# A change to a kernel

A Trainium2 kernel in raw Bass. Each change is traced through the code before it is run; then its result is given, and at the end why.

## The inputs

From the reference program:

~~~python
D_MODEL = 1024
BATCH = 1
SEQ = 256
DEPTH = 2
GRID_W = 64
CTX_LEN = 256
HEAD_DIM = 64
BRANCH_WIDTH = D_MODEL // 2
N_BRANCH = 4
DIFF_HEADS = BRANCH_WIDTH // (2 * HEAD_DIM)
NA_HEADS = BRANCH_WIDTH // HEAD_DIM
NA_KH = 8
NA_KW = 16
GQA_Q_HEADS = BRANCH_WIDTH // HEAD_DIM
GQA_KV_HEADS = 2
SWA_Q_HEADS = BRANCH_WIDTH // HEAD_DIM
SWA_KV_HEADS = 2
SWA_WINDOW = 128
Q_BLOCK = 128
D_FF = ((8 * D_MODEL // 3 + 255) // 256) * 256
FFN_RES_WEIGHT = 0.5
ROPE_THETA = 10000.0
NORM_EPS = 1e-6
N_MOD = 9
kernel_name = "hybrid_gated_branch_dit_block"
_drawn_inputs = setup_inputs
def setup_inputs(seed: int = 0) -> dict:
    key = jax.random.key(seed)
    ks = jax.random.split(key, 20)
    _, in_width = _segments()
    f32 = jnp.float32
    def w(k, shape, fan_in, mult=1.0):
        return jax.random.normal(k, shape, f32) * (mult * fan_in ** -0.5)
    def gain(k, shape):
        return 1.0 + 0.05 * jax.random.normal(k, shape, f32)
    return {
        "x": jax.random.normal(ks[0], (BATCH, SEQ, D_MODEL), f32),
        "c": jax.random.normal(ks[1], (BATCH, D_MODEL), f32),
        "ctx": jax.random.normal(ks[2], (BATCH, CTX_LEN, D_MODEL), f32),
        "c_ctx": jax.random.normal(ks[3], (D_MODEL,), f32),
        "w_mod": w(ks[4], (DEPTH, D_MODEL, N_MOD * D_MODEL), D_MODEL, 0.5),
        "b_mod": 0.02 * jax.random.normal(ks[5], (DEPTH, N_MOD * D_MODEL), f32),
        "norm_gain": gain(ks[6], (DEPTH, 6, D_MODEL)),
        "ffn_w_gate": w(ks[7], (DEPTH, 2, D_MODEL, D_FF), D_MODEL),
        "ffn_w_up": w(ks[8], (DEPTH, 2, D_MODEL, D_FF), D_MODEL),
        "ffn_w_down": w(ks[9], (DEPTH, 2, D_FF, D_MODEL), D_FF),
        "w_in": w(ks[10], (DEPTH, D_MODEL, in_width), D_MODEL),
        "w_branch": w(ks[11], (DEPTH, N_BRANCH, BRANCH_WIDTH, D_MODEL), BRANCH_WIDTH),
        "w_out": w(ks[12], (DEPTH, D_MODEL, D_MODEL), D_MODEL),
        "diff_lambda": 0.1 * jax.random.normal(ks[13], (DEPTH, 4, HEAD_DIM), f32),
        "diff_subln": gain(ks[14], (DEPTH, 2 * HEAD_DIM)),
        "na_bias": 0.1 * jax.random.normal(ks[15], (DEPTH, NA_HEADS, 2 * NA_KH - 1, 2 * NA_KW - 1), f32),
        "qk_norm": gain(ks[16], (DEPTH, 2, HEAD_DIM)),
        "sink": 0.5 * jax.random.normal(ks[17], (DEPTH, SWA_Q_HEADS), f32),
    }
def setup_inputs(seed=0):
    import zlib
    import numpy as np
    out = dict(_drawn_inputs(seed))
    spreads = {}
    factors = {'diff_lambda': 4.549,
     'diff_subln': 2.866,
     'na_bias': 32.311,
     'qk_norm': 8.0,
     'sink': 63.607}
    for name, (base, spread) in spreads.items():
        noise = np.random.default_rng([zlib.crc32(name.encode()), seed]).standard_normal(out[name].shape)
        drawn = base * np.exp(spread * noise) if base else spread * noise
        out[name] = jnp.asarray(drawn.astype(out[name].dtype))
    for name, factor in factors.items():
        out[name] = (out[name] * factor).astype(out[name].dtype)
    return out
~~~

## The kernel

This version passes the check below. Parts that the changes do not touch are left out, as marked.

~~~python
import math
from contextlib import ExitStack
import numpy as np
import concourse.bass as bass
from concourse import mybir
F32 = mybir.dt.float32
F32R = mybir.dt.float32r
ALU = mybir.AluOpType
ACT = mybir.ActivationFunctionType
AX = mybir.AxisListType
P = 128
D = 1024
DEPTH = 2
S_X = 256
S_C = 256
S_ALL = S_X + S_C
GRID_W = 64
HD = 64
KT = D // P
BW = D // 2
BT = BW // P
# ... lines 22 to 59 left out
    at, after = MOD_FIRST * KT, {}
# ... lines 61 to 76 left out
    at, starts = 0, {}
# ... lines 78 to 86 left out
        self.sem, self.base = sem, base
    def at(self, k):
        return self.base + k
# ... lines 90 to 92 left out
    def new(self, name, total):
        if name not in self.sems:
            self.sems[name] = self.ctx.enter_context(self.nc.semaphore(name))
            self.counts[name] = 0
        s = Signal(self.sems[name], self.counts[name])
        self.counts[name] += total
        return s
def past(k):
    return not isinstance(k, int) or k > 0
# ... lines 102 to 104 left out
def build(nc, tokens, small, cond, weights, mods, na_rows, h_kept, c_kept, out, stop=None):
    STARTS, N_UNITS = unit_starts()
    WIDTHS = [DOWN_K[u % 4] if name.startswith("down") else 8 for layer in range(DEPTH) for name, count in layer_units(layer) for u in range(count)]
    with ExitStack() as ctx:
# ... lines 109 to 113 left out
        KB = 1024
        at = 0
# ... lines 116 to 148 left out
        proj = place("proj", [12, S_ALL], F32, big - 16 * KB)
        at_mix = big + 8 * KB
        q_high = place("q_high", [BT, S_ALL], F32R, at_mix)
        q_low = place("q_low", [BT, S_ALL], F32R, at_mix + 8 * KB)
        q_all = place("q_all", [BT, S_ALL], F32, at_mix)
        k_all = place("k_all", [BT, S_ALL], F32, at_mix + 16 * KB)
# ... lines 155 to 160 left out
        prob = place("prob", [2, 2, S_ALL], F32, at_mix + 64 * KB)
        gate = place("gate", [KT, S_ALL], F32, at_mix + 72 * KB)
# ... lines 163 to 170 left out
        ps = ctx.enter_context(nc.psum_tensor("ps", [P, 8, 512], F32))
# ... lines 172 to 182 left out
        signals = Signals(nc, ctx)
# ... lines 184 to 213 left out
        def split_high(act, n):
            s, width = n % SLOTS, WIDTHS[n]
            act.wait_ge(landed[s].sem, (n // SLOTS + 1) * 16)
            act.activation(w_high[:, s, 0:width], raw[s][:, 0:width], ACT.Copy).then_inc(high_made.sem, 1)
        def split_low(dve, n):
            s, width = n % SLOTS, WIDTHS[n]
            dve.wait_ge(high_made.sem, n + 1)
            dve.tensor_tensor(w_low[s][:, 0:width], raw[s][:, 0:width],
                              w_high[:, s, 0:width], ALU.subtract).then_inc(low_made.sem, 1)
        def product_high(pe, n, n0, outs, x_high, x_low, first=True, before=None):
# ... lines 224 to 231 left out
        def product_low(pe, n, n0, outs, x_high, last=True):
# ... lines 233 to 238 left out
        def product(pe, n, n0, outs, x_high, x_low, first=True, last=True, before=None):
# ... lines 240 to 257 left out
        def mod_copy(act, g):
# ... lines 259 to 261 left out
            act.activation(mod_row[:, :], ps[:, mod_bank(g), 0:MOD_COLS], ACT.Copy).then_inc(mod_copied.sem, 1)
# ... lines 263 to 270 left out
        def mod_add(dve, g):
            dve.wait_ge(mod_turned.sem, g + 1)
            tiles = slice(KT * MOD_ORDER[g], KT * (MOD_ORDER[g] + 1))
            dve.tensor_tensor(mod[:, tiles].rearrange("p (j c) s -> p c j s", c=2), ps[:, 5, 0:2 * KT].rearrange("p (c j s) -> p c j s", c=2, s=2),
                              b_mod[:, tiles].rearrange("p (j c) s -> p c j s", c=2), ALU.add).then_inc(mod_added.sem, 1)
        def mod_tile(dve, q):
# ... lines 277 to 283 left out
            for s in range(2):
                done = dve.tensor_tensor_reduce(out=ps[:, 4 + 2 * s:6 + 2 * s].rearrange("p a b -> p (a b)"), in0=mod_raw[i % MOD_SLOTS][:, :], in1=c_all[:, s],
                                                scale=1.0, scalar=b_mod[:, tile, s:s + 1], op0=ALU.mult, op1=ALU.add,
# ... lines 287 to 304 left out
        class Modulation(Stage):
# ... lines 306 to 323 left out
            def scalar(self, act):
# ... lines 325 to 331 left out
                for l in range(DEPTH):
                    act.wait_ge(self.lam_steps.sem, self.lam_steps.at(5 * l + 3))
                    act.activation(lam[:, l, 2:4], lam[:, l, 0:2], ACT.Exp).then_inc(self.lam_exp.sem, 1)
# ... lines 335 to 339 left out
            def vector(self, dve):
                dve.wait_ge(loaded.sem, loaded.at(48))
                st = self.lam_steps
                for l in range(DEPTH):
# ... lines 344 to 346 left out
                    dve.tensor_tensor(prod, dl[:, :, 0], dl[:, :, 1], ALU.mult).then_inc(st.sem, 1)
                    dve.wait_ge(st.sem, st.at(5 * l + 1))
                    dve.tensor_reduce(lam[:, l, 0:2], prod, AX.X, ALU.add).then_inc(st.sem, 1)
                    dve.tensor_scalar(lam[:, l, 6:7], smv("subln", l, DEPTH), 1.0 - lam_init, None, ALU.mult).then_inc(st.sem, 1)
                    dve.wait_ge(self.lam_exp.sem, self.lam_exp.at(l + 1))
                    dve.tensor_tensor(lam[:, l, 4:5], lam[:, l, 3:4], lam[:, l, 2:3], ALU.subtract).then_inc(st.sem, 1)
                    dve.wait_ge(st.sem, st.at(5 * l + 4))
                    dve.tensor_scalar(lam[:, l, 5:6], lam[:, l, 4:5], -lam_init, None, ALU.add).then_inc(st.sem, 1)
# ... lines 355 to 363 left out
        def root(act, of, into, steps, scale):
            act.activation(into, of, ACT.Ln, scale=scale, bias=eps[:, 0:1]).then_inc(steps.sem, 1)
            act.wait_ge(steps.sem, steps.at(1))
            act.activation(into, into, ACT.Exp, scale=-0.5).then_inc(steps.sem, 1)
        class Norm(Stage):
# ... lines 369 to 393 left out
            def sums(self, pe):
# ... lines 395 to 414 left out
            def scalar(self, act):
# ... lines 416 to 425 left out
                for k in range(KT):
# ... lines 427 to 434 left out
                    act.activation(u_high[:, k, 0:T], sq[:, k % 2, 0:T], ACT.Copy).then_inc(self.high.sem, 1)
            def vector(self, dve):
# ... lines 437 to 443 left out
                def scale_y(k):
                    dve.tensor_tensor(y[:, k, 0:T], y[:, k, 0:T], r, ALU.mult).then_inc(self.y_scaled.sem, 1)
                def add_y(k):
                    dve.wait_ge(self.y_scaled.sem, self.y_scaled.at(k + 1))
                    dve.tensor_tensor(h[:, k, 0:T], h[:, k, 0:T], y[:, k, 0:T], ALU.add).then_inc(self.h_ready.sem, 1)
                def low(k):
                    dve.wait_ge(self.high.sem, self.high.at(k + 1))
                    dve.tensor_tensor(u_low[:, k, 0:T], sq[:, k % 2, 0:T], u_high[:, k, 0:T], ALU.subtract).then_inc(self.ready.sem, 1)
                if self.result:
                    dve.wait_ge(self.y_root.sem, self.y_root.at(2))
                    dve.wait_ge(self.summed.sem, self.summed.at(2))
                    dve.tensor_tensor(ssq[:, 0:T], ps[:, 2, 0:T], r, ALU.mult).then_inc(steps.sem, 1)
# ... lines 456 to 458 left out
                    dve.scalar_tensor_tensor(out=ssq[:, 0:T], in0=ps[:, 3, 0:T], scalar=2.0, in1=ssq[:, 0:T],
                                             op0=ALU.mult, op1=ALU.add).then_inc(steps.sem, 1)
                    dve.wait_ge(steps.sem, steps.at(2))
                    dve.tensor_tensor(ssq[:, 0:T], ssq[:, 0:T], r, ALU.mult).then_inc(steps.sem, 1)
                    dve.wait_ge(steps.sem, steps.at(3))
                    dve.tensor_tensor(power[:, 0:T], power[:, 0:T], ssq[:, 0:T], ALU.add).then_inc(steps.sem, 1)
# ... lines 465 to 471 left out
                for k in range(KT):
# ... lines 473 to 476 left out
                    dve.tensor_tensor(tmp[:, k % 2, 0:T], h[:, k, 0:T], R, ALU.mult).then_inc(self.scaled.sem, 1)
# ... lines 478 to 496 left out
        class Hidden(Stage):
# ... lines 498 to 549 left out
            def gated(self, dve, i, f, n):
# ... lines 551 to 555 left out
                dve.tensor_tensor(hid[:, f, 0:T], silu_g[:, f, 0:T], ps[:, 2 * f + 1, 0:T], ALU.mult).then_inc(self.steps.sem, 1)
# ... lines 557 to 561 left out
                dve.tensor_tensor(dst_l, hid[:, f, 0:T], dst_h, ALU.subtract).then_inc(self.ready.sem, 1)
        class Result(Stage):
# ... lines 564 to 603 left out
            def add(self, dve, m, b):
                T = self.T
                if m < KT - 1:
# ... lines 607 to 609 left out
                    else:
                        dve.wait_ge(self.squares.sem, self.squares.at(m))
                        dve.tensor_tensor(ssq[:, 0:T], ssq[:, 0:T], sq[:, b, 0:T], ALU.add).then_inc(self.squares.sem, 1)
# ... lines 613 to 615 left out
                dve.tensor_tensor(hy[:, b, 0:T] if m else cross[:, 0:T], y[:, m, 0:T], h[:, m, 0:T], ALU.mult).then_inc(self.crossed.sem, 1)
# ... lines 617 to 621 left out
                dve.tensor_tensor(energy[:, 0:T], energy[:, 0:T], sq_y[:, b, 0:T], ALU.add).then_inc(self.energies.sem, 1)
# ... lines 623 to 625 left out
                dve.tensor_tensor(cross[:, 0:T], cross[:, 0:T], hy[:, b, 0:T], ALU.add).then_inc(self.crosses.sem, 1)
        class Down(Result):
# ... lines 628 to 632 left out
            def rows(self, body):
# ... lines 634 to 677 left out
        class Residual(Stage):
# ... lines 679 to 690 left out
            def scalar(self, act):
                act.wait_ge(self.summed.sem, self.summed.at(1))
                root(act, ps[:, 7, 0:self.T], rstd[:, 0, 0:self.T], self.y_root, 1.0 / D)
            def vector(self, dve):
# ... lines 695 to 697 left out
                def scale_y(k):
                    dve.tensor_tensor(y[:, k, 0:T], y[:, k, 0:T], rstd[:, 0, 0:T], ALU.mult).then_inc(self.y_scaled.sem, 1)
                scale_y(0)
                for k in range(KT):
# ... lines 702 to 704 left out
                    dve.tensor_tensor(h[:, k, 0:T], h[:, k, 0:T], y[:, k, 0:T], ALU.add).then_inc(self.h_ready.sem, 1)
        class Branch(Stage):
            def __init__(self, layer, index, T, norm, before):
                self.l, self.index, self.b, self.T, self.norm, self.before = layer, index, BRANCHES[index], T, norm, before
# ... lines 709 to 714 stand in the diff
                self.prep += [(i, T, q_all[:, i]) for i in range(BT)]
                n = len(self.prep)
                self.steps = []
                for t in range(BT):
                    self.steps += [(t, q, 0, S_ALL) for q in (0, P)]
                    if T > S_X:
                        self.steps += [(t, q, S_X, S_C) for q in (S_X, S_X + P)]
                J = self.J = len(self.steps)
                NP = self.NP = J // 2
                follows = BRANCHES[index + 1] if index + 1 < len(BRANCHES) else None
                self.window = [("gate", m, T) for m in range(KT)]
                if follows:
                    self.window += [("proj", t, T if t < BT else S_ALL) for t in range(BT + 2 * N_K[follows])]
                self.n_window = STARTS[layer, b + "window"]
                self.n_mix = STARTS[layer, b + "mix"]
# ... lines 730 to 752 left out
                self.taken = signals.new("product_taken", len(self.window))
                self.v_turned = signals.new("v_turned", 4)
                self.v_zeroed = signals.new("v_zeroed", 1 if b == "C" else 0)
# ... lines 756 to 764 left out
                self.part_made = signals.new("qk_made", n)
                self.scored = signals.new("scores_ready", J)
                self.maxed = signals.new("row_max", J)
# ... lines 768 to 773 stand in the diff
                self.pt_made = signals.new("turned_probs_made", J)
                self.mixed = signals.new("values_mixed", NP)
                self.o_high = signals.new("branch_high_made", NP)
# ... lines 777 to 784 left out
                self.o_done = self.sub_squared if b == "A" else self.o_low
# ... lines 786 to 790 left out
            def carriers(self):
                keys, queries = list(range(self.nk)), list(range(self.nk, len(self.prep)))
                out, rotated = [], keys + queries if self.roped else []
                if self.before:
                    for c in range(BT):
                        turn = [i for i in rotated if min(i, BT - 1) == c] if self.b == "D" else []
# ... lines 797 to 799 left out
                    if self.b == "D":
                        rotated = []
                items = keys + queries
                n = self.ahead - (self.b == "C")
                for g in range(self.ahead):
                    turn = rotated[4 * g:4 * g + 4]
                    h = g - (self.b == "C")
                    out.append(("gate", g, turn, items[len(items) * h // n:len(items) * (h + 1) // n] if h >= 0 else []))
                return out
            def values(self, v, tt):
                if not self.padded:
# ... lines 811 to 816 stand in the diff
                return u if u < HEAD else 6 + u % 2
            def projection_width(self, u):
                return self.T if self.slots[u] < BT else S_ALL
            def first_projections(self, pe):
                n1 = STARTS[self.l, "Aproj"]
                self.norm.head(pe, [self.projection_bank(u) for u in range(HEAD)], self.projection_width(0))
                for u in range(self.tiles):
                    W, bank = self.projection_width(u), self.projection_bank(u)
                    if u < HEAD:
                        self.norm.head_low(pe, u, bank, W)
# ... lines 827 to 829 left out
                    product(pe, n1 + u, n1 + u, [(ps[:, bank, 0:W], [(k, k) for k in range(KT)])],
                            lambda k: u_high[:, k, 0:W], lambda k: u_low[:, k, 0:W])
# ... lines 832 to 843 stand in the diff
                    pe.wait_ge(self.projected.sem, self.projected.at(self.tiles))
                product_high(pe, n, n, outs, lambda k: u_high[:, k, 0:W], lambda k: u_low[:, k, 0:W])
# ... lines 846 to 848 left out
            def mix_unit(self, pe, c):
                if c == 0:
# ... lines 851 to 857 stand in the diff
                b, T, J, NP = self.b, self.T, self.J, self.NP
                if not self.before:
                    self.first_projections(pe)
                pe.wait_ge(self.staged.sem, self.staged.at(self.staged_at))
                for tt in range(4):
                    for c in range(self.nk):
                        v = pe.transpose(ps[:, tt, c * P:(c + 1) * P], proj[:, BT + self.nk + c, tt * P:(tt + 1) * P], ident)
# ... lines 865 to 867 left out
                for kind, c, _, _ in self.carriers():
                    if kind == "gate":
# ... lines 870 to 873 left out
                    for i in self.head_items(c):
# ... lines 875 to 879 left out
                        W = self.prep[i][1]
                        pe.matmul(ps[:, i % 4, 0:W], pairs, sq[:, i % 2, 0:W], start=True, stop=True).then_inc(self.head_summed.sem, 1)
                pe.wait_ge(self.part_made.sem, self.part_made.at(len(self.prep)))
                pe.wait_ge(self.v_made.sem, self.v_made.at(4))
                if b == "C":
                    pe.wait_ge(self.v_zeroed.sem, self.v_zeroed.at(1))
                if self.before:
                    pe.wait_ge(self.before.merged.sem, self.before.merged.at(KT))
# ... lines 888 to 898 stand in the diff
                    pe.wait_ge(self.probs.sem, self.probs.at(j + 1))
                    if past(j):
                        pe.wait_ge(self.pt_made.sem, self.pt_made.at(j))
                    for s in range(1 if b == "A" else 2):
                        for c in range(nkeys // P):
                            m = pe.transpose(ps[:, 2 + s, c * P:(c + 1) * P], prob[:, j % 2, s, c * P:(c + 1) * P], ident)
                    m.then_inc(self.flipped.sem, 1)
                def mix(p):
# ... lines 907 to 919 stand in the diff
                def sub_sum(p):
                    pe.wait_ge(self.sub_squared.sem, self.sub_squared.at(p + 1))
# ... lines 922 to 932 stand in the diff
                    if j % 2 == 0 and j:
                        mix(j // 2 - 1)
# ... lines 935 to 937 left out
                for at, (w, part) in enumerate(self.points[2 * J + 1]):
# ... lines 939 to 951 left out
            def window_taken(self, act, w):
                kind, t, W = self.window[w]
# ... lines 954 to 962 stand in the diff
                load_ln_exp(act)
                for i in range(n):
                    act.wait_ge(self.head_summed.sem, self.head_summed.at(i + 1))
                    W = self.prep[i][1]
                    act.activation(self.rstd_of(i)[:, 0:W], ps[:, i % 4, 0:W], ACT.Ln, scale=1.0 / HD, bias=eps[:, 0:1]).then_inc(self.head_rstd.sem, 1)
                for i in range(n):
                    act.wait_ge(self.head_rstd.sem, self.head_rstd.at(i + 1))
                    r = self.rstd_of(i)[:, 0:self.prep[i][1]]
                    act.activation(r, r, ACT.Exp, scale=-0.5).then_inc(self.head_rstd.sem, 1)
            def rstd_of(self, i):
                return head_rstd[:, i] if i < 4 else rstd[:, 0]
            def head_square(self, act, i):
                slot, W, _ = self.prep[i]
                if past(i - 1):
                    act.wait_ge(self.head_summed.sem, self.head_summed.at(i - 1))
                act.activation(sq[:, i % 2, 0:W], proj[:, slot, 0:W], ACT.Square).then_inc(self.head_squared.sem, 1)
            def keep_qk(self, act, i):
                slot, W, into = self.prep[i]
                if self.roped:
                    act.wait_ge(self.turned.sem, self.turned.at(i + 1))
                act.activation(into[:, 0:W], proj[:, slot, 0:W], ACT.Copy).then_inc(self.part_made.sem, 1)
            def scalar(self, act):
                b, T, J, NP = self.b, self.T, self.J, self.NP
                if not self.before:
                    n1 = STARTS[self.l, "Aproj"]
                    act.wait_ge(h_saved.sem, h_saved.at(16 * KT * (self.l + 1)))
                    for u in range(self.tiles):
                        if u + AHEAD >= HEAD:
                            split_next(act, split_high, n1 + u, n1 + u)
                        W, bank = self.projection_width(u), self.projection_bank(u)
                        act.wait_ge(used.sem, n1 + u + 1)
                        act.activation(proj[:, self.slots[u], 0:W], ps[:, bank, 0:W], ACT.Copy).then_inc(self.projected.sem, 1)
                act.wait_ge(self.staged.sem, self.staged.at(self.staged_at))
                for tt in range(4):
                    act.wait_ge(self.v_turned.sem, self.v_turned.at(tt + 1))
                    into, of = self.values(v_all, tt)
                    act.activation(into, of, ACT.Copy).then_inc(self.v_made.sem, 1)
# ... lines 1000 to 1016 left out
                def exps(j):
                    nkeys = self.steps[j][3]
                    act.wait_ge(self.shifted.sem, self.shifted.at(j + 1))
                    if past(j - 1):
                        act.wait_ge(self.flipped.sem, self.flipped.at(j - 1))
                    if b == "D":
# ... lines 1023 to 1029 stand in the diff
                    nkeys, ns = self.steps[j][3], 1 if b == "A" else 2
                    half = slice(j % 2 * P, (j % 2 + 1) * P)
                    act.wait_ge(self.flipped.sem, self.flipped.at(j + 1))
                    if j >= 4:
                        act.wait_ge(self.mixed.sem, self.mixed.at(j // 2 - 1))
                    act.activation(pt[:, j // 2 % 2, 0:ns, 0:nkeys // P, half], ps[:, 2:2 + ns, 0:nkeys].rearrange("p s (c q) -> p s c q", q=P),
                                   ACT.Copy).then_inc(self.pt_made.sem, 1)
                def high_of_out(p):
                    t, q, _, _ = self.steps[2 * p]
                    bank = 4 + p % 2
                    act.wait_ge(self.mixed.sem, self.mixed.at(p + 1))
                    if b == "A":
                        act.activation(o_a[:, t, q:q + S_X], ps[:, bank, 0:S_X], ACT.Copy).then_inc(self.o_high.sem, 1)
                        if p >= 2:
                            act.wait_ge(self.sub_summed.sem, self.sub_summed.at(p - 1))
# ... lines 1045 to 1051 stand in the diff
                            o = act.activation(q_high[rows, t, q:q + S_X], ps[rows, bank, s * S_X:(s + 1) * S_X], ACT.Copy)
                    o.then_inc(self.o_high.sem, 1)
                def sub_root(p):
# ... lines 1055 to 1059 left out
                    r = rstd[:, p % 2, 0:S_X]
                    act.activation(r, ps[:, 4 + p % 2, S_X:2 * S_X], ACT.Ln, scale=1.0 / P, bias=eps[:, 0:1]).then_inc(self.sub_rstd.sem, 1)
                    act.wait_ge(self.sub_rstd.sem, self.sub_rstd.at(2 * p + 1))
                    act.activation(r, r, ACT.Exp, scale=-0.5).then_inc(self.sub_rstd.sem, 1)
                def sub_high(p):
                    t, q, _, _ = self.steps[2 * p]
                    act.wait_ge(self.sub_scaled.sem, self.sub_scaled.at(p + 1))
                    act.activation(q_high[:, t, q:q + S_X], tmp[:, p % 2, 0:S_X], ACT.Copy).then_inc(self.sub_high.sem, 1)
# ... lines 1068 to 1098 left out
            def ropes(self, dve, items):
                def buffer(i):
                    return sq[:, i % 4 // 2, i % 2 * S_X:(i % 2 + 1) * S_X]
                for i in items:
                    if past(i - 3):
                        dve.wait_ge(self.turned.sem, self.turned.at(i - 3))
                    dve.stream_shuffle(buffer(i), proj[:, self.prep[i][0], 0:S_X], [(p + 16) % 32 for p in range(32)])\
                        .then_inc(self.shuffled.sem, 1)
                for i in items:
                    dve.wait_ge(self.shuffled.sem, self.shuffled.at(i + 1))
                    dve.tensor_tensor(buffer(i), buffer(i), sm("sin"), ALU.mult).then_inc(self.sined.sem, 1)
                for i in items:
                    x = proj[:, self.prep[i][0], 0:S_X]
                    dve.wait_ge(self.cosined.sem, self.cosined.at(i + 1))
                    dve.wait_ge(self.sined.sem, self.sined.at(i + 1))
                    dve.tensor_tensor(x, x, buffer(i), ALU.add).then_inc(self.turned.sem, 1)
            def head_scale(self, dve, i):
                slot, W, _ = self.prep[i]
                dve.wait_ge(self.head_rstd.sem, self.head_rstd.at(len(self.prep) + i + 1))
                g = smv("qk_gain", self.l, DEPTH)[:, (1 if slot >= BT else 0):(2 if slot >= BT else 1)]
# ... lines 1119 to 1125 stand in the diff
                    z = ps[:, b0 + r, 0:T]
                    if self.index == 0:
                        dve.scalar_tensor_tensor(out=acc[:, m, 0:T], in0=gate[:, m, 0:T], scalar=1.0, in1=z,
                                                 op0=ALU.add, op1=ALU.mult).then_inc(self.merged.sem, 1)
                    else:
                        if past(m - 1):
                            dve.wait_ge(self.merged.sem, self.merged.at(m - 1))
                        dve.scalar_tensor_tensor(out=tmp[:, m % 2, 0:T], in0=gate[:, m, 0:T], scalar=1.0, in1=z,
                                                 op0=ALU.add, op1=ALU.mult).then_inc(self.gated.sem, 1)
                        dve.wait_ge(self.gated.sem, self.gated.at(m + 1))
                        dve.tensor_tensor(acc[:, m, 0:T], acc[:, m, 0:T], tmp[:, m % 2, 0:T], ALU.add).then_inc(self.merged.sem, 1)
            def vector(self, dve):
                b, T, J, NP = self.b, self.T, self.J, self.NP
# ... lines 1139 to 1144 left out
                for kind, c, turn, _ in self.carriers():
                    if kind == "mix":
                        n = self.before.n_mix + c
# ... lines 1148 to 1155 left out
                        if self.normed and c == 0:
                            dve.wait_ge(self.head_normed.sem, self.head_normed.at(len(self.prep)))
                    self.ropes(dve, turn)
# ... lines 1159 to 1165 stand in the diff
                        dve.wait_ge(bias_landed[f % NA_SLOTS].sem, 16 * (n // NA_SLOTS + 1))
                        dve.scalar_tensor_tensor(out=both[:, :, 0:S_X], in0=na_bias[:, f % NA_SLOTS], scalar=1.0 / SCALE,
                                                 in1=both[:, :, 0:S_X], op0=ALU.mult, op1=ALU.add).then_inc(self.masked.sem, 1)
                        dve.wait_ge(self.masked.sem, self.masked.at(f + 1))
                    if b == "D" and key == 0:
                        a = P - q
                        m = smv("mask", pattern="p (i s k) -> p i s k", i=2, s=2)[:, q // P]
                        dve.tensor_tensor(both[:, :, a:a + P], both[:, :, a:a + P], m, ALU.add).then_inc(self.masked.sem, 1)
                        dve.wait_ge(self.masked.sem, self.masked.at(f + 1))
                    if past(j - 1):
                        dve.wait_ge(self.probs.sem, self.probs.at(j - 1))
                    dve.tensor_reduce(stat[:, j % 2, 0], both[:, :, 0:nkeys], AX.X, ALU.max).then_inc(self.maxed.sem, 1)
                    dve.wait_ge(self.maxed.sem, self.maxed.at(j + 1))
# ... lines 1179 to 1186 stand in the diff
                        dve.tensor_scalar(stat[:, j % 2, 1], stat[:, j % 2, 0], -SCALE, None, ALU.mult).then_inc(self.shifted.sem, 1)
                def scale_probs(j):
                    nkeys = self.steps[j][3]
                    st = stat[:, j % 2]
# ... lines 1191 to 1197 stand in the diff
                        dve.reciprocal(st[:, 3], total).then_inc(self.sums.sem, 1)
                        dve.wait_ge(self.sums.sem, self.sums.at(3 * j + 1))
                        dve.tensor_scalar(prob[:, j % 2, 0, 0:nkeys], prob[:, j % 2, 0, 0:nkeys], st[:, 3, 0:1], None, ALU.mult)
                        dve.tensor_scalar(st[:, 4, 1:2], st[:, 3, 1:2], lam[:, self.l, 5:6], None, ALU.mult).then_inc(self.sums.sem, 2)
                        dve.wait_ge(self.sums.sem, self.sums.at(3 * j + 3))
                        dve.scalar_tensor_tensor(out=prob[:, j % 2, 0, 0:nkeys], in0=prob[:, j % 2, 1, 0:nkeys], scalar=st[:, 4, 1:2],
                                                 in1=prob[:, j % 2, 0, 0:nkeys], op0=ALU.mult, op1=ALU.add).then_inc(self.probs.sem, 1)
                    else:
                        dve.reciprocal(st[:, 3], total).then_inc(self.sums.sem, 1 if b == "D" else 3)
                        dve.wait_ge(self.sums.sem, self.sums.at(3 * j + 3))
                        for s in range(2):
                            m = dve.tensor_scalar(prob[:, j % 2, s, 0:nkeys], prob[:, j % 2, s, 0:nkeys], st[:, 3, s:s + 1], None, ALU.mult)
                        m.then_inc(self.probs.sem, 1)
                def low_of_out(p):
                    t, q, _, _ = self.steps[2 * p]
# ... lines 1213 to 1219 stand in the diff
                        rows = slice(s * HD, (s + 1) * HD)
                        o = dve.tensor_tensor(q_low[rows, t, q:q + S_X], ps[rows, bank, s * S_X:(s + 1) * S_X],
                                              q_high[rows, t, q:q + S_X], ALU.subtract)
                    o.then_inc(self.o_low.sem, 1)
                def sub_scale(p):
                    t, q, _, _ = self.steps[2 * p]
                    dve.wait_ge(self.sub_rstd.sem, self.sub_rstd.at(2 * p + 2))
                    dve.scalar_tensor_tensor(out=tmp[:, p % 2, 0:S_X], in0=o_a[:, t, q:q + S_X], scalar=lam[:, self.l, 6:7],
                                             in1=rstd[:, p % 2, 0:S_X], op0=ALU.mult, op1=ALU.mult).then_inc(self.sub_scaled.sem, 1)
                def sub_low(p):
                    t, q, _, _ = self.steps[2 * p]
# ... lines 1231 to 1242 stand in the diff
                    if b == "A":
                        for p in self.subs(j - 1):
                            sub_scale(p)
# ... lines 1246 to 1250 left out
                if b != "A":
                    low_of_out(NP - 1)
                    self.window_splits(dve, split_low, 2 * J + 1)
                    return
                for p in self.subs(J - 2):
                    sub_low(p)
                for p in self.subs(J - 1):
# ... lines 1258 to 1263 left out
            def pool(self, pool):
# ... lines 1265 to 1267 left out
                if self.roped:
                    for i, (slot, W, _) in enumerate(self.prep):
                        x = proj[:, slot, 0:S_X]
                        pool.wait_ge(self.shuffled.sem, self.shuffled.at(i + 1))
                        pool.tensor_tensor(x, x, sm("cos"), ALU.mult).then_inc(self.cosined.sem, 1)
# ... lines 1273 to 1285 left out
        class Merge(Stage):
# ... lines 1287 to 1290 left out
            def tensor(self, pe):
                pe.wait_ge(self.branch.y_ready.sem, self.branch.y_ready.at(self.branch.y_count))
                for c in range(BT):
                    self.branch.mix_unit(pe, c)
            def scalar(self, act):
                for c in range(BT):
                    n = self.branch.n_mix + c
                    split_next(act, split_high, n, n)
                    if c == 0:
                        act.wait_ge(self.branch.o_low.sem, self.branch.o_low.at(self.branch.NP))
                    for m in (2 * c, 2 * c + 1):
                        act.wait_ge(self.branch.merged.sem, self.branch.merged.at(m + 1))
                        act.activation(a_high[:, m, 0:self.T], acc[:, m, 0:self.T], ACT.Copy, scale=0.5).then_inc(self.high.sem, 1)
            def vector(self, dve):
                for c in range(BT):
# ... lines 1306 to 1308 left out
                    for m in (2 * c, 2 * c + 1):
                        dve.wait_ge(self.high.sem, self.high.at(m + 1))
                        dve.scalar_tensor_tensor(out=a_low[:, m, 0:self.T], in0=acc[:, m, 0:self.T], scalar=0.5, in1=a_high[:, m, 0:self.T],
                                                 op0=ALU.mult, op1=ALU.subtract).then_inc(self.low.sem, 1)
        class Out(Result):
# ... lines 1314 to 1331 left out
            def vector(self, dve):
                self.gains(dve)
                for m in range(KT):
                    n = self.n0 + m
                    split_next(dve, split_low, n, n)
                    self.add(dve, m, m % 2)
        result, norms, mixers = None, {}, {}
        stages.append(Modulation())
        for layer in range(DEPTH):
            last = layer == DEPTH - 1
            for j in range(3):
                T = S_ALL if j < 2 or not last else S_X
                norm = norms[layer, j] = Norm(layer, j, T, result)
                stages.append(norm)
                if j == 1:
                    T = S_X if last else S_ALL
                    branches = []
# ... lines 1349 to 1354 stand in the diff
                    result = Out(layer, T, merge)
                else:
# ... lines 1357 to 1360 left out
        residual = Residual(DEPTH - 1, 2, S_X, result)
# ... lines 1362 to 1366 left out
        def _(sp):
# ... lines 1368 to 1415 left out
            for k in range(KT):
                sp.wait_ge(residual.h_ready.sem, residual.h_ready.at(k + 1))
                sp.dma_start(out[:, k], h[:, k, 0:S_X]).then_inc(stored.sem, 16)
# ... lines 1419 to 1443 left out
    seg, at = {}, 0
# ... lines 1445 to 1452 left out
def lay_out(inp):
# ... lines 1454 to 1468 left out
    for l in range(DEPTH):
        def ffn(j):
            both = np.stack([k8(a["ffn_w_gate"][l, j]), k8(a["ffn_w_up"][l, j])], 1)
# ... lines 1472 to 1522 left out
    rows = S_X // GRID_W
# ... lines 1524 to 1549 left out
~~~

## The check

Each version is built for the chip and then run in the instruction-level simulator with its race detector on. The run must end, and the outputs must be finite and agree with the reference within bounds. A version can fail by a data race, a semaphore race, a deadlock, NaN or inf, wrong values, a read of memory that it has not written, or a refusal by the build. The simulator fills memory that was never written with NaN and refuses most reads of bytes that still belong to an earlier tile.

## Change 1, to the kernel above

~~~diff
--- before.py
+++ after.py
@@ -709,6 +709,8 @@
                 b = self.b
                 self.nk = N_K[b]
                 self.tiles = BT + 2 * self.nk
+                self.deep = b == "D" or b == "C" and T == S_X
+                self.early = 2 if self.deep else 1
                 self.padded = self.nk == 1
                 self.roped, self.normed = b != "B", b == "C"
                 self.prep = [(BT + i, S_ALL, k_all[:, i]) for i in range(self.nk)]
@@ -768,6 +770,7 @@
                 self.shifted = signals.new("shift_ready", J)
                 self.sunk = signals.new("sink_shifted", J if b == "D" else 0)
                 self.expd = signals.new("exp_ready", J)
+                self.capped = signals.new("row_max_with_sink", J if b == "D" else 0)
                 self.sums = signals.new("sum_steps", 3 * J)
                 self.probs = signals.new("probs_ready", J)
                 self.flipped = signals.new("probs_turned", J)
@@ -811,6 +814,14 @@
                     return v[:, tt, 0:self.nk * P], ps[:, tt, 0:self.nk * P]
                 return (v[:, tt, 0:6 * HD].rearrange("p (s x) -> p s x", s=2)[:, :, 0:HD],
                         ps[:, tt, 0:P].rearrange("p (s x) -> p s x", s=2))
+            def score_bank(self, j):
+                return 6 * (j % 2) if self.deep else 0
+            def window_bank(self, w):
+                return 5 if self.deep else 6 + w % 2
+            def out_of(self, p):
+                return ps[:, 4 if self.deep else 4 + p % 2, 0:S_X]
+            def mix_bank(self, c):
+                return 4 + 2 * (c % 2) if self.mix_swapped else 6 - 2 * (c % 2)
             def head_items(self, c):
                 return [i for i in range(len(self.prep)) if self.normed and i // 2 == c]
             def projection_bank(self, u):
@@ -832,12 +843,13 @@
             def window_part(self, pe, w, part):
                 kind, t, W = self.window[w]
                 n = self.n_window + w
-                outs = [(ps[:, 6 + w % 2, 0:W], [(k, k) for k in range(KT)])]
+                outs = [(ps[:, self.window_bank(w), 0:W], [(k, k) for k in range(KT)])]
                 if part == "low":
                     product_low(pe, n, n, outs, lambda k: u_high[:, k, 0:W])
                     return
-                if w >= 2:
-                    pe.wait_ge(self.taken.sem, self.taken.at(w - 1))
+                banks = 1 if self.deep else 2
+                if w >= banks:
+                    pe.wait_ge(self.taken.sem, self.taken.at(w - banks + 1))
                 elif self.before:
                     pe.wait_ge(self.before.merged.sem, self.before.merged.at(6))
                 else:
@@ -851,7 +863,7 @@
                     pe.wait_ge(self.taken.sem, self.taken.at(len(self.window)))
                 if c >= 2:
                     pe.wait_ge(self.merged.sem, self.merged.at(2 * c - 2))
-                T, n, b0 = self.T, self.n_mix + c, 6 - 2 * (c % 2)
+                T, n, b0 = self.T, self.n_mix + c, self.mix_bank(c)
                 product(pe, n, n, [(ps[:, b0 + r, 0:T], [(4 * r + k, k) for k in range(BT)]) for r in range(2)],
                         lambda k: q_high[:, k, 0:T], lambda k: q_low[:, k, 0:T])
             def tensor(self, pe):
@@ -888,11 +900,11 @@
                 def scores(j):
                     t, q, key, nkeys = self.steps[j]
                     kt = t if self.nk == BT else 0
-                    if past(j):
-                        pe.wait_ge(self.expd.sem, self.expd.at(j))
+                    if past(j + 1 - self.early):
+                        pe.wait_ge(self.expd.sem, self.expd.at(j + 1 - self.early))
                     for s in range(2):
                         rows = slice(s * HD, (s + 1) * HD)
-                        m = pe.matmul(ps[:, s, 0:nkeys], q_all[rows, t, q:q + P], k_all[rows, kt, key:key + nkeys], start=True, stop=True)
+                        m = pe.matmul(ps[:, self.score_bank(j) + s, 0:nkeys], q_all[rows, t, q:q + P], k_all[rows, kt, key:key + nkeys], start=True, stop=True)
                     m.then_inc(self.scored.sem, 1)
                 def flip(j):
                     nkeys = self.steps[j][3]
@@ -907,13 +919,13 @@
                     t, _, key, nkeys = self.steps[2 * p]
                     vt = t if self.nk == BT else 0
                     pe.wait_ge(self.pt_made.sem, self.pt_made.at(2 * p + 2))
-                    if p >= 2:
-                        pe.wait_ge(self.o_done.sem, self.o_done.at(p - 1))
+                    if p >= (1 if self.deep else 2):
+                        pe.wait_ge(self.o_done.sem, self.o_done.at(p if self.deep else p - 1))
                     heads = [(s, c) for s in range(1 if b == "A" else 2) for c in range(nkeys // P)]
                     apart = b == "B"
                     n = len(heads) // 2 if apart else len(heads)
                     for a, (s, c) in enumerate(heads):
-                        into = ps[:, 4 + p % 2, s * S_X:(s + 1) * S_X] if apart else ps[:, 4 + p % 2, 0:S_X]
+                        into = ps[:, 4 + p % 2, s * S_X:(s + 1) * S_X] if apart else self.out_of(p)
                         col = s if self.padded else vt
                         m = pe.matmul(into, v_all[:, key // P + c, col * P:(col + 1) * P], pt[:, p % 2, s, c], start=a % n == 0, stop=a % n == n - 1)
                     m.then_inc(self.mixed.sem, 1)
@@ -922,11 +934,12 @@
                     if p >= 2:
                         pe.wait_ge(self.sub_rstd.sem, self.sub_rstd.at(2 * p - 3))
                     pe.matmul(ps[:, 4 + p % 2, S_X:2 * S_X], ones[:, :], sq[:, p % 2, 0:S_X], start=True, stop=True).then_inc(self.sub_summed.sem, 1)
-                scores(0)
+                for j in range(self.early):
+                    scores(j)
                 self.window_parts(pe, 0)
                 for j in range(J):
-                    if j + 1 < J:
-                        scores(j + 1)
+                    if j + self.early < J:
+                        scores(j + self.early)
                     self.window_parts(pe, 1 + 2 * j)
                     if b == "A" and j % 2 and j >= 3:
                         sub_sum((j - 3) // 2)
@@ -954,9 +967,9 @@
                 n = self.n_window + w
                 act.wait_ge(used.sem, n + 1)
                 if kind == "gate":
-                    i = act.activation(gate[:, t, 0:W], ps[:, 6 + w % 2, 0:W], ACT.Tanh, scale=0.5)
+                    i = act.activation(gate[:, t, 0:W], ps[:, self.window_bank(w), 0:W], ACT.Tanh, scale=0.5)
                 else:
-                    i = act.activation(proj[:, t, 0:W], ps[:, 6 + w % 2, 0:W], ACT.Copy)
+                    i = act.activation(proj[:, t, 0:W], ps[:, self.window_bank(w), 0:W], ACT.Copy)
                 i.then_inc(self.taken.sem, 1)
             def heads_rstd(self, act):
                 n = len(self.prep)
@@ -1023,7 +1036,7 @@
                         act.wait_ge(self.sunk.sem, self.sunk.at(j + 1))
                         act.activation(stat[:, j % 2, 4], stat[:, j % 2, 3], ACT.Exp)
                     for s in range(2):
-                        e = act.activation(prob[:, j % 2, s, 0:nkeys], ps[:, s, 0:nkeys], ACT.Exp,
+                        e = act.activation(prob[:, j % 2, s, 0:nkeys], ps[:, self.score_bank(j) + s, 0:nkeys], ACT.Exp,
                                            bias=stat[:, j % 2, 1, s:s + 1], scale=SCALE, accum_out=stat[:, j % 2, 2, s:s + 1])
                     e.then_inc(self.expd.sem, 1)
                 def keep_probs(j):
@@ -1045,7 +1058,7 @@
                         act.activation(sq[:, p % 2, 0:S_X], ps[:, bank, 0:S_X], ACT.Square).then_inc(self.sub_squared.sem, 1)
                         return
                     if b != "B":
-                        o = act.activation(q_high[:, t, q:q + S_X], ps[:, bank, 0:S_X], ACT.Copy)
+                        o = act.activation(q_high[:, t, q:q + S_X], self.out_of(p), ACT.Copy)
                     else:
                         for s in range(2):
                             rows = slice(s * HD, (s + 1) * HD)
@@ -1119,7 +1132,7 @@
                 dve.scalar_tensor_tensor(out=proj[:, slot, 0:W], in0=proj[:, slot, 0:W], scalar=g, in1=self.rstd_of(i)[:, 0:W],
                                          op0=ALU.mult, op1=ALU.mult).then_inc(self.head_normed.sem, 1)
             def merge(self, dve, c):
-                b0, T = 6 - 2 * (c % 2), self.T
+                b0, T = self.mix_bank(c), self.T
                 dve.wait_ge(used.sem, self.n_mix + c + 1)
                 for r in range(2):
                     m = 2 * c + r
@@ -1159,7 +1172,7 @@
                 def row_max(j):
                     t, q, key, nkeys = self.steps[j]
                     f = sum(step[2] == 0 for step in self.steps[:j])
-                    both = ps[:, 0:2]
+                    both = ps[:, self.score_bank(j):self.score_bank(j) + 2]
                     dve.wait_ge(self.scored.sem, self.scored.at(j + 1))
                     if b == "B" and key == 0:
                         n = self.l * 8 + f
@@ -1179,8 +1192,8 @@
                     if b == "D":
                         sink = smv("sink", self.l, DEPTH, "p (t s) -> p t s", s=2)[:, t]
                         dve.scalar_tensor_tensor(out=stat[:, j % 2, 5], in0=stat[:, j % 2, 0], scalar=SCALE, in1=sink,
-                                                 op0=ALU.mult, op1=ALU.max).then_inc(self.sums.sem, 1)
-                        dve.wait_ge(self.sums.sem, self.sums.at(3 * j + 1))
+                                                 op0=ALU.mult, op1=ALU.max).then_inc(self.capped.sem, 1)
+                        dve.wait_ge(self.capped.sem, self.capped.at(j + 1))
                         dve.tensor_tensor(stat[:, j % 2, 3], sink, stat[:, j % 2, 5], ALU.subtract).then_inc(self.sunk.sem, 1)
                         dve.tensor_scalar(stat[:, j % 2, 1], stat[:, j % 2, 5], -1.0, None, ALU.mult).then_inc(self.shifted.sem, 1)
                     else:
@@ -1191,7 +1204,7 @@
                     total = st[:, 2]
                     dve.wait_ge(self.expd.sem, self.expd.at(j + 1))
                     if b == "D":
-                        dve.tensor_tensor(st[:, 5], st[:, 2], st[:, 4], ALU.add).then_inc(self.sums.sem, 1)
+                        dve.tensor_tensor(st[:, 5], st[:, 2], st[:, 4], ALU.add).then_inc(self.sums.sem, 2)
                         dve.wait_ge(self.sums.sem, self.sums.at(3 * j + 2))
                         total = st[:, 5]
                     if b == "A":
@@ -1213,7 +1226,7 @@
                     bank = 4 + p % 2
                     dve.wait_ge(self.o_high.sem, self.o_high.at(p + 1))
                     if b != "B":
-                        dve.tensor_tensor(q_low[:, t, q:q + S_X], ps[:, bank, 0:S_X], q_high[:, t, q:q + S_X], ALU.subtract)\
+                        dve.tensor_tensor(q_low[:, t, q:q + S_X], self.out_of(p), q_high[:, t, q:q + S_X], ALU.subtract)\
                             .then_inc(self.o_low.sem, 1)
                         return
                     for s in range(2):
@@ -1231,12 +1244,13 @@
                     dve.wait_ge(self.sub_high.sem, self.sub_high.at(p + 1))
                     dve.tensor_tensor(q_low[:, t, q:q + S_X], tmp[:, p % 2, 0:S_X], q_high[:, t, q:q + S_X], ALU.subtract)\
                         .then_inc(self.sub_low.sem, 1)
-                row_max(0)
+                for j in range(self.early):
+                    row_max(j)
                 self.window_splits(dve, split_low, 0)
                 scale_probs(0)
                 for j in range(J):
-                    if j + 1 < J:
-                        row_max(j + 1)
+                    if j + self.early < J:
+                        row_max(j + self.early)
                     self.window_splits(dve, split_low, 1 + 2 * j)
                     if j + 1 < J:
                         scale_probs(j + 1)
@@ -1349,6 +1363,8 @@
                     for i in range(len(BRANCHES)):
                         branches.append(Branch(layer, i, T, norm, branches[-1] if branches else None))
                         mixers[layer, BRANCHES[i]] = branches[-1]
+                    for i, branch in enumerate(branches):
+                        branch.mix_swapped = i + 1 < len(branches) and branches[i + 1].deep
                     stages += branches
                     merge = Merge(layer, T, branches[-1])
                     stages.append(merge)
~~~

### Trace

1. Hunks in order.
- `__init__`: `deep` is true for D, and for C when `T == S_X` (last layer); `early` is 2 or 1.
- New signal `capped`, total J for D.
- Helpers: `score_bank` (0 or 6), `window_bank` (5), `out_of` (bank 4), `mix_bank` (4/6 when swapped, else 6/4).
- `window_part`: output bank and `taken` wait.
- `mix_unit`: `b0`.
- `scores`: `expd` wait and bank.
- `mix`: `o_done` wait and destination.
- PE loop: scores issued `early` ahead.
- `window_taken`, `exps`, `high_of_out`: read banks.
- `merge`: `b0`.
- `row_max`: bank; D's first step moves from `sums` to `capped`.
- `scale_probs`: D's add increments `sums` by 2.
- `low_of_out`: read bank.
- DVE loop: `row_max` issued `early` ahead.
- Build loop: sets `mix_swapped`.

2. Bank map for a deep branch: scores in 0,1 (even j) and 6,7 (odd j), flips in 2,3, mix output in 4, window in 5. All eight are used, none twice. With branch order A to D, `mix_swapped` is true for C in both layers and for B in the last layer. D is last, so false.

3. Step counts. `T > S_X` gives 4 steps per t, J = 16, NP = 8 (D, layer 0). `T == S_X` gives J = 8, NP = 4 (C and D, layer 1).

4. Semaphore totals for D. `sums` per j: 2 from the add, 1 from `reciprocal` (`1 if b == "D" else 3`), total 3, matching `3 * J`. The waits `3 * j + 2` and `3 * j + 3` meet those values: 2 and 3 at j=0, 47 and 48 at j=15. `capped` rises once per j and is awaited at `j + 1`. The counts agree.

5. Score-bank reuse on PE. `scores(j)` waits `expd.at(j - 1)`, the exps of step j-2, which read the same pair. j=0: `past(-1)` false. j=1: `past(0)` false. j=2: `expd.at(1)`, exps(0) on banks 0,1. j=7: `expd.at(6)`, exps(5) on 6,7. DVE's access in `row_max(j-2)` ended earlier, since exps waits `shifted`. Closed for j ≥ 2.

6. First use of banks 6,7 by `scores(1)`: could the previous branch's merge still read them? The line `pe.wait_ge(self.before.merged.sem, self.before.merged.at(KT))` stands before the scores and covers all four mix units. Both deep branches have a `before`.

7. Bank 5 by window unit 0: it waits `before.merged.at(6)`. With the swap, c=0,2 use banks 4,5 and c=1,3 use 6,7. Merged count 6 covers m=0..5, so c=2 is finished with bank 5. Later units wait `taken.at(w)`, the read of w-1. In `mix_unit`, c ≥ 2 waits `merged.at(2c - 2)`: c=2 waits 2, c=3 waits 4, same parity. c=0 now writes banks 4,5; it waits `taken.at(len(self.window))`, and line 850, the only other candidate for guarding bank 4, is left out.

8. Bank 4 by `mix(p)`: waits `o_done.at(p)`, which is `o_low` for C and D, so `low_of_out(p-1)` has read it, after `o_high`. `start=a % n == 0` opens one group of n = 2·nkeys/128 matmuls (8 at 512 keys). Where `low_of_out` sits in the DVE loop is left out (lines 1246 to 1250), so a cycle through it cannot be tested.

9. The new DVE order for deep: `row_max(0)`, `row_max(1)`, `scale_probs(0)`, then trip j: `row_max(j+2)`, `scale_probs(j+1)`. `stat` has two slots, `j % 2`. Does `row_max(j+2)` overwrite slot `j % 2` while step j still uses it? The guard is `if past(j - 1): dve.wait_ge(self.probs.sem, self.probs.at(j - 1))`. In `row_max(2)`: `probs.at(1)`, the last multiply of `scale_probs(0)`, which directly precedes it on DVE. The Trainium skill (VectorE: DVE Perf Modes) warns that a same-engine read-after-write between consecutive DVE ops is not safe without a semaphore; here the hazard is an overwrite, and this wait orders it. `scale_probs(0)` waited `expd.at(1)`, so ACT's reads of `stat[:, 0, 1]` are done too. `row_max(7)` waits `probs.at(6)`, `scale_probs(5)`, issued in trip 4 before it. No cycle there.

10. D's fields in the other slot. `row_max(1)` writes `stat[:, 1, 5]`, reads it after `capped.at(2)`, in two ops signalling `sunk` and `shifted`. `scale_probs(1)` rewrites `st[:, 5]` after `expd.at(2)`; exps(1) waited `shifted.at(2)` and `sunk.at(2)`. Ordered. `stat[:, 1, 4]` is written by ACT's sink Exp, and read after `expd`, raised by a later ACT activation; ACT's queue is strict FIFO per the Trainium skill (PSUM — Partial Sum Buffer), and the increment fires on that later instruction's completion.

11. `masked` count in D: `f` counts key-0 steps before j. Layer 0: j=0,1 give f=0,1; j=2,3 have key 256 and no mask; j=4 gives f=2. `row_max` keeps ascending order, so `masked.at(f + 1)` holds. The mask add now targets `ps[:, 6:8, a:a+128]` for odd j: DVE, one PSUM input, fp32 write, legal.

12. `q_high` aliases `q_all` (both at `at_mix`). `high_of_out(p)` overwrites `[:, t, q:q+256]`, read by scores 2p and 2p+1 only. Moving scores earlier only lengthens the margin: `mixed` follows both on PE.

13. Cycle test on printed waits. PE trip j: `scores(j+2)` needs exps(j); then, presumably in lines 930 to 932, the flip of j needs `probs.at(j+1)`. Exps(j) needs `shifted.at(j+1)` and `flipped.at(j-1)`. j=0: `row_max(0)` needs scores(0), issued. DVE reaches `row_max(1)` before `window_splits(dve, split_low, 0)`; scores(1) precedes `window_parts(pe, 0)`, so it is met. DVE trip 0: `row_max(2)` needs scores(2), which PE issues after `window_parts(pe, 0)` (splits at point 0, already issued by DVE) and exps(0). Trip j: `row_max(j+2)` precedes splits `1 + 2j`, and `scores(j+2)` precedes parts `1 + 2j`. The shape is consistent.

14. The single window bank couples PE to ACT: high part of w needs `taken.at(w)`, which needs `used` of the low part of w-1, and must stand in ACT's stream before anything that needs later PE work. Previously only `taken.at(w - 1)` was needed. If ACT issues `window_taken(w-1)` after an exps that PE's next scores or flip must feed, or if high(w) precedes low(w-1) on PE, the run hangs. The `points` table (lines 730 to 752) and ACT's loop (1068 to 1098) are left out, and the diff does not alter them. The same holds for the tighter `o_done.at(p)`.

15. Carriers of the deep branch: gate units at carrier time write bank 5 while mix units of the previous branch use 4,5 for c=0,2. The carriers list puts mix entries first, and step 7's wait covers unit 0. Head sums and value transposes use banks 0 to 3, untouched.

16. Weighing. No printed line shows a fault: counts balance and every reused bank has a wait. The open risk is a hang from the two tightened waits, decided by unprinted lines. The riskiest new access is `scores(1)` writing banks 6,7, closed by `self.before.merged.at(KT)`, next to the `stat` overwrite closed by `probs.at(j - 1)`. The forecast is a pass, with deadlock as the main alternative.

Verdict before the run: it passes the check (chance of passing: 62 in 100).

### Result

The version passed the check. It also gave the right result on a Trainium2 chip.

## Why change 1 passed

A near version failed with a data race:

~~~text
PsumBankConflict: PSUM bank conflict (core 0): PE WRITE(ps) and the earlier DVE READ(ps) both use PSUM bank 4, partitions 0-31, and nothing orders them: the earlier instruction is DVE instruction #1020 and engine PE is only synchronized with DVE instructions through #1019.
Prior Instruction I-6721 : DVE TensorTensor wait:S[branch_high_made]>=25 out=[dt.float32r@q_low_102_set:[[2048, 128], [1, 256]]] in=[dt.float32@ps_set+2048:[[4096, 128], [1, 256]], dt.float32r@q_high_101_set:[[2048, 128], [1, 256]]] op=AluOpType.subtract  update:S[branch_low_made]++1
[cut]
~~~

From that version to this one:

~~~diff
--- before.py
+++ after.py
@@ -820,5 +820,5 @@
                 return 5 if self.deep else 6 + w % 2
             def out_of(self, p):
-                return ps[:, 4, p % 2 * S_X:(p % 2 + 1) * S_X] if self.deep else ps[:, 4 + p % 2, 0:S_X]
+                return ps[:, 4 if self.deep else 4 + p % 2, 0:S_X]
             def mix_bank(self, c):
                 return 4 + 2 * (c % 2) if self.mix_swapped else 6 - 2 * (c % 2)
@@ -920,6 +920,6 @@
                     vt = t if self.nk == BT else 0
                     pe.wait_ge(self.pt_made.sem, self.pt_made.at(2 * p + 2))
-                    if p >= 2:
-                        pe.wait_ge(self.o_done.sem, self.o_done.at(p - 1))
+                    if p >= (1 if self.deep else 2):
+                        pe.wait_ge(self.o_done.sem, self.o_done.at(p if self.deep else p - 1))
                     heads = [(s, c) for s in range(1 if b == "A" else 2) for c in range(nkeys // P)]
                     apart = b == "B"
~~~

The tightest spot is bank 4. A deep branch spends banks 0, 1, 6 and 7 on scores and bank 5 on the window, so every `mix(p)` writes bank 4. The wait `self.o_done.at(p if self.deep else p - 1)`, taken from `p >= 1`, holds `mix(p)` until `low_of_out(p - 1)` has completed. That read had itself waited on `o_high`, so ACT's read is finished too.

The rule comes from the Trainium skill (PSUM — Partial Sum Buffer): two engines must be kept apart per bank and 32-partition quadrant, even on disjoint columns. The message applies it.

The near version alternated halves of bank 4, `p % 2 * S_X`, and kept `if p >= 2:`. I-6721 is the subtraction in `low_of_out`, reading `ps_set+2048`, which is 4 × 512: bank 4, column 0. With branches in order A to D and NP = 8 in layer 0, `branch_high_made>=25` is 24 + 1, so D with p = 0. The printed part of the message does not name the PE write. Among the printed PE writes to bank 4 only `mix(1)` fits: it writes columns 256 to 511 with no `o_done` wait, while `mix(0)` precedes the read and `mix(2)` waits `o_done.at(1)`.

In the original kernel the looser wait sufficed because `4 + p % 2` alternated whole banks.

The trace in hindsight. The forecast was right. Step 8 decided it: `mix(p)` waits `o_done.at(p)`. Step 16 ranked other accesses as riskier than bank 4.

Step 7 is false in "line 850 ... is left out": that line is the printed `if c == 0:`, followed directly by the `taken` wait. The guard on bank 4 for c = 0 was therefore not established.

Step 13 is false in "presumably in lines 930 to 932, the flip": those lines hold `self.window_parts(pe, 1 + 2 * j)` and the `sub_sum` call; the flip call is left out.

Steps 2, 13 and 15 rested on left-out lines or a guess. The result settles the hang doubts of steps 8 and 14: the run ended.

To carry over. When a change folds two alternating PSUM banks into one, check that each matmul write waits for the last ScalarE or VectorE read of the immediately preceding result. Splitting the bank by columns does not count as double buffering.
